# A change to a kernel

A Trainium2 kernel in raw Bass. Each change is traced through the code before it is run; then its result is given, and at the end why.

## The inputs

From the reference program:

~~~python
D_MODEL = 1024
BATCH = 1
SEQ = 256
DEPTH = 1
N_MEM = 256
D_LRU = D_MODEL // 2
LRU_BLOCKS = 8
LRU_BLOCK_DIM = D_LRU // LRU_BLOCKS
CONV_WIDTH = 4
LRU_C = 8.0
D_ATTN = D_MODEL - D_LRU
ATTN_HEADS = 8
ATTN_HEAD_DIM = D_ATTN // ATTN_HEADS
MOBA_BLOCK = 256
MOBA_TOPK = 3
MOBA_Q_CHUNK = 16
D_IN = 2 * D_LRU + 3 * D_ATTN
CROSS_HEADS = 4
CROSS_HEAD_DIM = D_MODEL // CROSS_HEADS
PEER_KEYS = 128
PEER_EXPERTS = PEER_KEYS * PEER_KEYS
PEER_HEADS = 8
PEER_TOPK = 16
PEER_QDIM = 256
PEER_HALF = PEER_QDIM // 2
PEER_TOKEN_CHUNK = 128
PEER_V_SCALE = 0.5
EPS = 1e-6
NEG = -1e30
kernel_name = "hymba_rglru_moba_peer_block"
_drawn_inputs = setup_inputs
def setup_inputs(seed: int = 0) -> dict:
    key = jax.random.key(seed)
    ks = jax.random.split(key, 32)
    def normal(k, shape, scale):
        return jax.random.normal(k, shape, jnp.float32) * scale
    def gain(k, shape):
        return 1.0 + normal(k, shape, 0.02)
    L = DEPTH
    u_a = jax.random.uniform(ks[8], (L, D_LRU), jnp.float32, minval=0.9, maxval=0.999)
    p_a = u_a ** (1.0 / LRU_C)
    lru_lambda = jnp.log(p_a) - jnp.log1p(-p_a)
    return {
        "x": normal(ks[0], (BATCH, SEQ, D_MODEL), 1.0),
        "mem": normal(ks[1], (BATCH, N_MEM, D_MODEL), 1.0),
        "ln_mix_g": gain(ks[2], (L, D_MODEL)),
        "w_in": normal(ks[3], (L, D_MODEL, D_IN), D_MODEL ** -0.5),
        "conv_w": normal(ks[4], (L, CONV_WIDTH, D_LRU), CONV_WIDTH ** -0.5),
        "conv_b": normal(ks[5], (L, D_LRU), 0.01),
        "lru_wa": normal(ks[6], (L, LRU_BLOCKS, LRU_BLOCK_DIM, LRU_BLOCK_DIM), LRU_BLOCK_DIM ** -0.5),
        "lru_ba": normal(ks[7], (L, D_LRU), 0.01),
        "lru_wx": normal(ks[9], (L, LRU_BLOCKS, LRU_BLOCK_DIM, LRU_BLOCK_DIM), LRU_BLOCK_DIM ** -0.5),
        "lru_bx": normal(ks[10], (L, D_LRU), 0.01),
        "lru_lambda": lru_lambda,
        "gn_lru_g": gain(ks[11], (L, D_LRU)),
        "gn_attn_g": gain(ks[12], (L, D_ATTN)),
        "w_out": normal(ks[13], (L, D_MODEL, D_MODEL), D_MODEL ** -0.5),
        "ln_cross_g": gain(ks[14], (L, D_MODEL)),
        "ln_mem_g": gain(ks[15], (L, D_MODEL)),
        "w_cq": normal(ks[16], (L, D_MODEL, D_MODEL), D_MODEL ** -0.5),
        "w_ck": normal(ks[17], (L, D_MODEL, D_MODEL), D_MODEL ** -0.5),
        "w_cv": normal(ks[18], (L, D_MODEL, D_MODEL), D_MODEL ** -0.5),
        "w_co": normal(ks[19], (L, D_MODEL, D_MODEL), D_MODEL ** -0.5),
        "ln_ffn_g": gain(ks[20], (L, D_MODEL)),
        "peer_wq": normal(ks[21], (L, D_MODEL, PEER_HEADS * PEER_QDIM), D_MODEL ** -0.5),
        "peer_subkeys": normal(ks[22], (L, PEER_HEADS, 2, PEER_KEYS, PEER_HALF), PEER_HALF ** -0.5),
        "peer_u": normal(ks[23], (L, PEER_EXPERTS, D_MODEL), D_MODEL ** -0.5),
        "peer_v": normal(ks[24], (L, PEER_EXPERTS, D_MODEL), PEER_V_SCALE),
        "ln_final_g": gain(ks[25], (D_MODEL,)),
    }
def setup_inputs(seed=0):
    import zlib
    import numpy as np
    out = dict(_drawn_inputs(seed))
    spreads = {}
    factors = {'lru_ba': 8.0,
     'lru_bx': 6.934,
     'gn_lru_g': 2.789,
     'ln_cross_g': 7.406,
     'ln_mem_g': 6.05,
     'ln_final_g': 7.841,
     'ln_ffn_g': 8.0}
    for name, (base, spread) in spreads.items():
        noise = np.random.default_rng([zlib.crc32(name.encode()), seed]).standard_normal(out[name].shape)
        drawn = base * np.exp(spread * noise) if base else spread * noise
        out[name] = __import__('jax').numpy.asarray(drawn.astype(out[name].dtype))
    for name, factor in factors.items():
        out[name] = (out[name] * factor).astype(out[name].dtype)
    return out
~~~

## The kernel

This version passes the check below. Parts that the changes do not touch are left out, as marked.

~~~python
from contextlib import ExitStack
import concourse.bass as bass
from concourse import mybir
F32 = mybir.dt.float32
F32R = mybir.dt.float32r
U32 = mybir.dt.uint32
ALU = mybir.AluOpType
ACT = mybir.ActivationFunctionType
X = mybir.AxisListType.X
XY = mybir.AxisListType.XY
ds = bass.ds
P = 128
T, D = 256, 1024
TT, DC = T // P, D // P
LC = 4
HEADS, DH = 8, 64
CHEADS, CDH = 4, 256
PH, TOPK, KEYS = 8, 16, 128
CONV = 4
EPS = 1e-6
NEG = -1e30
LOWEST = -3.0e38
WCOL = 256
PAR = {}
_at = 0
for _name, _n in (("ln_mix", DC), ("ln_mem", DC), ("ln_cross", DC), ("ln_ffn", DC), ("gn_lru", LC), ("gn_attn", LC), ("ln_final", DC),
                  ("conv_w", CONV * LC), ("conv_b", LC), ("ba", LC), ("bx", LC), ("lam", LC)):
    PAR[_name] = (_at, _n)
    _at += _n
NPAR = _at
UNITS = ([("w_in", WCOL * i, "cols") for i in range(8)] + [("w_in", WCOL * i, "rows") for i in range(8, 10)]
         + [("w_ck", WCOL * i, "cols") for i in range(4)] + [("w_cv", WCOL * i, "rows") for i in range(3)]
         + [("w_out", WCOL * i, "groups") for i in range(4)] + [("w_cv", WCOL * 3, "rows")]
         + [("w_cq", WCOL * i, "cols") for i in range(4)] + [("w_co", WCOL * i, "rows") for i in range(4)]
         + [("w_pq", WCOL * i, "cols") for i in range(8)])
U_LRU, U_GATE, U_Q, U_K, U_V, U_CK, U_CV, U_OUT, U_CV3, U_CQ, U_CO, U_PQ = 0, 2, 4, 6, 8, 10, 14, 17, 21, 22, 26, 30
NU = len(UNITS)
WRAW = 4
POOL_LOW = (U_CQ, U_PQ)
ACT_SCALED = ((2, 1), (3, 0))
DVE_EVAC = set(range(U_OUT, U_CV3)) | set(range(U_CO, U_PQ))
GRP = 4
NS = 32
DT = T - NS
HT = P - 2 * NS
OT = 32
NGRP = OT // GRP
WT = P + HT
NSD = NS * PH * TOPK // P
FMA0, NVG = 34, 3
NZERO = 6
WBK = 2
NWB = KEYS // WBK
SETS = ((0, 0, 64, 8), (0, 64, 64, 8), (1, 0, 32, 4), (1, 32, 32, 4))
BATCHES = ((0, 0, 1), (0, 1, 3), (0, 3, 5), (0, 5, PH), (1, 0, PH))
EARLY = 2
PARTS0 = 14
HALVES = 0
WEAVE = 92
ROUTE0 = 95
def build(nc, x, mem, par, wa, wx, w, keys_t, u_t, v, wmap, adump, xres, out):
    ctx = ExitStack()
    with ctx:
        base = 16512
        def at(name, off, shape, dt=F32):
            return nc.alloc_sbuf_tensor_at(name, [P] + shape, dt, offset=base + off)
        def sem(name):
            return ctx.enter_context(nc.semaphore(name))
        K = 1024
        act_s = at("act_s", 0, [KEYS, NS])
        act_w = at("act_w", 16 * K, [KEYS, DT])
        vg = at("vg", 0, [NVG, D])
        acc_s = at("acc_s", 12 * K, [D])
        fin = at("fin", 16 * K, [DC, T])
        ysq = at("ysq", 24 * K, [DC, T])
        rst = at("rst", 32 * K, [T])
        xr = at("xr", 128 * K, [TT, D])
        xt = at("xt", 136 * K, [DC, 2, T], F32R)
        raw = at("raw", 152 * K, [2, 2, D])
        hl = at("hl", 168 * K, [2, 2, D], F32R)
        hl2 = at("hl2", 128 * K, [2, D], F32R)
        hl3v = at("hl3v", 136 * K, [2, D], F32R)
        xr2 = at("xr2", 144 * K, [TT, D])
        m = 184 * K
        ident = at("ident", m, [P]); m += 512
# ... lines 86 to 94 left out
        mask = at("mask", m, [3 * P])
        krow = at("krow", m, [TT, 3, P])
        zeros = at("zeros", m + 4 * K, [512])
        oh_i = at("oh_i", m, [2, GRP, P])
        oh_j = at("oh_j", m + 4 * K, [2, GRP, P])
        m += 8 * K
        kt3 = at("kt3", m, [3, OT])
        gate_s = at("gate_s", m + 384, [NSD])
        idx_v = at("idx_v", m + 512, [NSD], U32)
        idx_a = at("idx_a", m + 640, [NSD], U32)
        late = at("late", m + 768, [2, OT])
# ... lines 106 to 110 left out
        candw = at("candw", m + K, [256])
        eq = at("eq", m, [2, TOPK, TOPK])
        rwork = at("rwork", m + 2 * K, [P])
        topv = at("topv", m + 2 * K + 512, [3, TOPK])
        topi = at("topi", m + 2 * K + 704, [3, TOPK], U32)
        posu = at("posu", m + 2 * K + 896, [2, TOPK], U32)
        dest = at("dest", m + 3 * K + 512, [PH * TOPK])
        m += 4 * K + 512
        gate = at("gate", m, [WT]); m += 768
# ... lines 120 to 128 left out
        qct = at("qct", 72 * K, [DC, T])
        keys = at("keys", 80 * K, [2 * PH, KEYS])
        xs = at("xs", 88 * K, [TT, D])
        pbuf = at("pbuf", 88 * K, [2, 512])
        ptr = at("ptr", 92 * K, [2, 512])
        mixt = at("mixt", 96 * K, [DC, 2, T], F32R)
        oct_ = at("oct", 96 * K, [DC, 2, T], F32R)
        qpt = at("qpt", 96 * K, [2 * PH, T])
        kct = at("kct", 112 * K, [DC, T])
        bd = at("bd", 120 * K, [2, LC, P])
# ... lines 139 to 144 left out
        def flat(ap):
            return ap.rearrange("p a b -> p (a b)")
        bank = [ctx.enter_context(nc.psum_tensor(f"bank{i}", [P, 512], F32)) for i in range(4, 8)]
        acc = ctx.enter_context(nc.psum_tensor("acc", [P, 4, 512], F32))
        SS, RS = 0, 16
        ND = 32
        SP = 48
        QS = 96
        WARM = 104
        GS = 72
# ... lines 155 to 189 left out
        def pcol(name, c, n=1):
            o = PAR[name][0] + c
            return pars[:, o:o + n]
        def rows(ap):
            return ap.rearrange("(t p) d -> p t d", p=P)
        wd = {n: a.rearrange("(c p) n -> p c n", p=P) for n, a in w.items()}
        vd = v.rearrange("(i q j) d -> q i j d", i=KEYS, j=2)
        SCB, TRB, OUB = 0, 2, 3
        def wsplit(eng, u):
            if u in POOL_LOW:
                eng.wait_ge(s_wlp, POOL_LOW.index(u) + 1)
            else:
                eng.wait_ge(s_wl, u + 1 - sum(1 for k in POOL_LOW if k < u))
        def wevac(eng, u):
            if u in (U_CV3 - 1, U_PQ - 1):
                eng.wait_ge(s_res, TT if u < U_CQ else 2 * TT)
            elif u in DVE_EVAC:
                eng.wait_ge(s_wevd, sum(1 for k in DVE_EVAC - {U_CV3 - 1} if k <= u))
            else:
                eng.wait_ge(s_weva, sum(1 for k in range(u + 1) if k not in DVE_EVAC))
        def norm_count(n, t):
            return TT * n + t + 1 + (n > 1)
        def part_key(n):
            return -(-3 * (n - PARTS0 + 1) // 2) - 1
        def set_ranks(ap, k):
            o = PH * sum(nr for _, _, _, nr in SETS[:k])
            return ap[:, o:o + PH * SETS[k][3]].rearrange("p (h r) -> p h r", h=PH)
        def batch_key(b):
            t, h0, h1 = BATCHES[b]
            return part_key(4 * (PH * t + h1) - 1)
        def eslot(k, part, second):
            return (hl[:, 0], hl[:, 1], hl2, hl3v if second else hl3u)[k][:, part]
        wz = wmap.rearrange("(p a n) o -> p a (n o)", p=P, n=512)
        wm = wmap.rearrange("(i j t) o -> i j (t o)", i=KEYS, t=WT)
        def ubank(j):
            return bank[j % 4] if j < WEAVE else bank[j % 2]
        def group_token(g):
            return HT + OT - GRP * (g + 1)
        def wslots(p):
            return (whl if p % 4 < 2 else whl2)[:, 2 * (p % 2):2 * (p % 2) + 2]
        def fma_step(c):
            return FMA0 + c * (KEYS - 4 - FMA0) // NSD
        ones_sq = iota
        def vbank(c):
            return acc[:, c] if c < 4 else bank[c - 4]
        def placed(j):
            return GRP * max(0, min(NGRP, (j - ROUTE0) // 2 + 1))
        block = ctx.enter_context(nc.Block())
        @block.sync
        def _(sp):
# ... lines 240 to 244 left out
            def unit(u):
                name, c0, _ = UNITS[u]
                if u >= WRAW:
                    wsplit(sp, u - WRAW)
                sp.dma_start(wraw[:, u % WRAW], wd[name][:, :, c0:c0 + WCOL]).then_inc(s_wr[u % WRAW], 16)
# ... lines 250 to 254 left out
            for k, src in enumerate((wa, wx)):
                for half in range(2):
                    q = slice(64 * half, 64 * half + 64)
                    sp.dma_start(bd[q, k, :, q], src[half::2].rearrange("m d e -> d m e")).then_inc(s_bd, 16)
            for u in range(WRAW, NU):
                unit(u)
# ... lines 261 to 272 left out
            def dump(j0, j1):
                sp.wait_ge(s_ua, j1)
                sp.dma_start(ad[:, j0:j1], act_s[:, j0:j1]).then_inc(s_ad, 16)
# ... lines 276 to 282 left out
            for k in range(4):
                sp.wait_ge(s_ul, KEYS - 4 + k + 1)
                sp.dma_start(raw[:, k // 2, k % 2], vd[k // 2][:, k % 2]).then_inc(s_raw[k], 16)
            sp.wait_ge(s_rt, TT * PH)
            for k, (_, _, _, nr) in enumerate(SETS):
                sp.wait_ge(s_sca[k], 16 * nr * PH)
            def weights(p):
                if p >= 2:
                    sp.wait_ge(s_A, p - 1)
                sp.dma_start(wblk[:, p % 2], wm[:, WBK * p:WBK * p + WBK]).then_inc(s_wb[p % 2], 16)
# ... lines 293 to 307 left out
        def _(pool):
# ... lines 309 to 326 left out
            nc.gpsimd.memset(cx[:, :, 0:CONV - 1], 0.0).then_inc(s_const, 1)
            def add(dst, src):
                return nc.gpsimd.tensor_tensor(dst, dst, src, ALU.add)
            pool.wait_ge(s_gss, 1)
            add(r_[:, 0], r_[:, 1]).then_inc(s_gad, 1)
            add(r_[:, 2], r_[:, 3]).then_inc(s_gad, 1)
            pool.wait_ge(s_gad, 2)
            add(r_[:, 0], r_[:, 2]).then_inc(s_gad, 1)
            for c in range(1, LC):
                pool.wait_ge(s_gss, 1 + c + 1)
                pool.wait_ge(s_gad, 2 + c)
                add(i_[:, 0], i_[:, c]).then_inc(s_gad, 1)
            for u in POOL_LOW:
                pool.wait_ge(s_wh, u + 1)
# ... lines 341 to 343 left out
            for b, (t, h0, h1) in enumerate(BATCHES):
                pool.wait_ge(s_gr, b + 1)
                for h in range(h0, h1):
                    for k in (2 * t, 2 * t + 1):
# ... lines 348 to 350 left out
                        for r in range(nr):
                            nc.gpsimd.indirect_dma_start(
                                out=wmap, out_offset=bass.IndirectOffsetOnAxis(ap=set_ranks(widx, k)[:, h, r:r + 1], axis=0),
                                in_=set_ranks(gate, k)[:, h, r:r + 1], in_offset=None, compute_op=ALU.add).then_inc(s_sca[k], 16)
            def weigh(b, q):
                aw = act_w[:, ds(b * WBK, WBK), 0:WT]
                nc.gpsimd.tensor_tensor(aw, aw, wblk[:, q], ALU.mult).then_inc(s_A, 1)
# ... lines 358 to 367 left out
            for c in range(NSD):
                if c >= NVG:
                    pool.wait_ge(s_fma, c - NVG + 1)
                nc.gpsimd.indirect_dma_start(out=vg[:, c % NVG], out_offset=None, in_=v,
                                             in_offset=bass.IndirectOffsetOnAxis(ap=idx_v[:, c:c + 1], axis=0)).then_inc(s_vg[c % NVG], 16)
        @block.scalar
        def _(act):
            def w_high(u):
                act.wait_ge(s_wr[u % WRAW], 16 * (u // WRAW + 1))
                if u >= 2:
                    act.wait_ge(s_wmm, u - 1)
                nc.scalar.activation(wsp[:, u % 2, 0], wraw[:, u % WRAW], ACT.Copy).then_inc(s_wh, 1)
            def unit(u):
                if u + 2 < NU:
                    w_high(u + 2)
                if u not in DVE_EVAC:
                    take_out(u)
            def take_out(u):
                act.wait_ge(s_wmm, u + 1)
                dst = unit_dst(u)
                for k in range(2):
                    last = nc.scalar.activation(dst(k), acc[:, 2 * (u % 2) + k, 0:WCOL], ACT.Copy)
                last.then_inc(s_weva, 1)
            def warm_sqrt():
                nc.scalar.activation(stat[:, WARM + 1:WARM + 2], stat[:, WARM:WARM + 1], ACT.Sqrt)
            def tile_deviation(n, t):
                act.wait_ge(s_var, norm_count(n, t))
                nc.scalar.activation(stat[:, RS + 2 * n + t:RS + 2 * n + t + 1], stat[:, SS + 2 * n + t:SS + 2 * n + t + 1],
                                     ACT.Sqrt).then_inc(s_std, 1)
            def squares(n, t, src, junk):
                nc.scalar.activation(junk[:, t], src[:, t], ACT.Square,
                                     accum_out=stat[:, SS + 2 * n + t:SS + 2 * n + t + 1]).then_inc(s_sq, 1)
            def split0(c0, c1):
                return nc.scalar.activation(wsp[:, 0, 0, c0:c1], wraw[:, 0, c0:c1], ACT.Copy)
            def t_high(k, gain, dst):
                for c in range(DC):
                    if c % 2 == 0:
                        act.wait_ge(s_tr, 4 * k + c // 2 + 1)
                    nc.scalar.activation(dst[:, c, 0], bank[c // 2][:, T * (c % 2):T * (c % 2) + T], ACT.Copy,
                                         scale=pcol(gain, c)).then_inc(s_th, 1)
            def unit_dst(u):
                def cols(dst, u0):
                    return lambda k: dst[:, 2 * (u - u0) + k]
                def token_rows(dst, u0):
                    return lambda k: dst[:, k, WCOL * (u - u0):WCOL * (u - u0) + WCOL]
                if u < U_GATE:
                    return lambda k: cx[:, 2 * u + k, CONV - 1:]
                for u1, f, dst, u0 in ((U_Q, cols, gel, U_GATE), (U_K, cols, qt, U_Q), (U_V, cols, ktt, U_K),
                                       (U_CK, token_rows, v_sb, U_V), (U_CV, cols, kct, U_CK), (U_OUT, token_rows, vc, U_CV), (U_CQ, token_rows, vc, U_CV3 - 3),
                                       (U_CO, cols, qct, U_CQ), (NU, cols, qpt, U_PQ)):
                    if u < u1:
                        return f(dst, u0)
# ... lines 420 to 466 left out
            def group_high(c):
                src, gain = (a_, "gn_lru") if c < LC else (ya, "gn_attn")
                nc.scalar.activation(mixt[:, c, 0], src[:, c % LC], ACT.Copy, scale=pcol(gain, c % LC)).then_inc(s_gh, 1)
            def softmax_exp(n, scale, widths, src):
                slot = n % 2
                st = ND + 6 * slot
                act.wait_ge(s_mx, n + 1)
                o = 0
                for t, wdt in enumerate(widths):
                    last = nc.scalar.activation(pbuf[:, slot, o:o + wdt], src[:, o:o + wdt], ACT.Exp, scale=scale,
                                                bias=stat[:, st + t:st + t + 1], accum_out=stat[:, st + 2 + t:st + 3 + t])
                    o += wdt
                last.then_inc(s_ex, 1)
            def probs_t(n, cols):
                slot = n % 2
                act.wait_ge(s_pt, n + 1)
                if n >= 2:
                    act.wait_ge(s_pv, n - 1)
                nc.scalar.activation(ptr[:, slot, 0:cols], bank[TRB][:, 0:cols], ACT.Copy).then_inc(s_pe, 1)
            def head_group(c):
                act.wait_ge(s_pve, 2 * c + 2)
                group_high(LC + c)
                nc.scalar.activation(i_[:, c], ya[:, c], ACT.Square).then_inc(s_gss, 1)
# ... lines 490 to 508 left out
            def residual_units(u0, n):
                def quarter(t, q):
                    c = QS + 4 * t + q
                    return nc.scalar.activation(xs[:, t, WCOL * q:WCOL * q + WCOL], xr[:, t, WCOL * q:WCOL * q + WCOL],
                                                ACT.Square, accum_out=stat[:, c:c + 1])
# ... lines 514 to 519 left out
                for t in range(TT):
                    act.wait_ge(s_res, TT * (n - 2) + t + 1)
                    quarter(t, 3).then_inc(s_sq, 1)
                    tile_deviation(n, t)
                    if n == 2 and t == 0:
                        w_high(U_CQ)
                    if (n, t) in ACT_SCALED:
# ... lines 527 to 529 left out
            def after_norm(u, k, gain):
                act.wait_ge(s_wr[(u + 2) % WRAW], 16 * ((u + 2) // WRAW + 1))
                act.wait_ge(s_wmm, u + 1)
                nc.scalar.activation(wsp[:, u % 2, 0, 0:4], wraw[:, (u + 2) % WRAW, 0:4], ACT.Copy)
                t_high(k, gain, xt)
                nc.scalar.activation(wsp[:, u % 2, 0, 4:8], wraw[:, (u + 2) % WRAW, 4:8], ACT.Copy).then_inc(s_wh, 1)
# ... lines 536 to 538 left out
            def cross_exp(h):
                n = HEADS + h
                softmax_exp(n, CDH ** -0.5, (T, T), bank[SCB + n % 2])
            def cross_out(h):
                act.wait_ge(s_pv, HEADS + h + 1)
                nc.scalar.activation(oct_[:, 2 * h:2 * h + 2, 0], bank[OUB][:].rearrange("p (c t) -> p c t", c=2),
                                     ACT.Copy).then_inc(s_gh, 1)
# ... lines 546 to 562 left out
            residual_units(U_CO, 3)
            after_norm(U_PQ - 1, 3, "ln_ffn")
            sr = srow[:].rearrange("p (t h) a k -> p t h (a k)", t=TT)
            def key_rows(h):
                act.wait_ge(s_ks, h + 1)
                nc.scalar.activation(sr[:, :, h], bank[h % 4][:].rearrange("p (t n) -> p t n", t=TT), ACT.Copy).then_inc(s_ke, 1)
            def gate_exp(b):
                t, h0, h1 = BATCHES[b]
                act.wait_ge(s_rt, PH * t + h1)
                ex = krow[:, t, 2, TOPK * h0:TOPK * h1]
                nc.scalar.activation(ex, ex, ACT.Exp).then_inc(s_ge, 1)
            def split_high(k, landed, free, ready, second=False):
                if landed is not None:
                    act.wait_ge(s_raw[k], landed)
                if free is not None:
                    act.wait_ge(*free)
                nc.scalar.activation(eslot(k, 0, second), raw[:, k // 2, k % 2], ACT.Copy).then_inc(ready, 1)
            def gelu(j):
                act.wait_ge(s_um, j + 1)
                n = placed(j)
                nc.scalar.activation(act_w[:, j, 0:DT - n], ubank(j)[:, 0:DT - n], ACT.Gelu)
                if n:
                    if j >= ROUTE0 + 2:
                        act.wait_ge(s_fx, j - ROUTE0 - 1)
                    nc.scalar.activation(late[:, j % 2, 0:n], ubank(j)[:, DT - n:DT], ACT.Gelu)
                nc.scalar.activation(act_s[:, j], ubank(j)[:, DT:T], ACT.Gelu).then_inc(s_ua, 1)
            def onehots_j(g):
                t0, slot = group_token(g) - HT, g % 2
                if g >= 2:
                    act.wait_ge(s_gm, g - 1)
                for k in range(GRP):
                    last = nc.scalar.activation(oh_j[:, slot, k], iota[:], ACT.Square, scale=-1.0,
                                                bias=kt3[:, 1, t0 + k:t0 + k + 1])
                last.then_inc(s_ojq, 1)
                act.wait_ge(s_ojq, g + 1)
                nc.scalar.activation(oh_j[:, slot], oh_j[:, slot], ACT.Relu, scale=-1.0, bias=ones[:, 0:1]).then_inc(s_oja, 1)
            for u in range(U_PQ, NU):
                take_out(u)
                if u + 2 < NU:
                    w_high(u + 2)
                if u < NU - 1:
                    key_rows(u - U_PQ)
                if u == U_PQ + 2:
                    gate_exp(0)
                if u == U_PQ + 5:
                    act.wait_ge(s_pv, HEADS + CHEADS)
                if u > U_PQ + 5:
                    split_high(u - U_PQ - 6, 16, None, s_uh)
            split_high(2, 16, (s_xd, 16), s_uh)
            key_rows(PH - 1)
            split_high(3, 16, None, s_uh)
            gate_exp(1)
            act.wait_ge(s_zero, 16 * NZERO)
            def a_high(p):
                act.wait_ge(s_A, p + 1)
                nc.scalar.activation(wslots(p)[:, :, 0], act_w[:, 2 * p:2 * p + 2], ACT.Copy).then_inc(s_Wh, 1)
            exps = EARLY
            for j in range(KEYS):
                gelu(j)
                landed = 16 * ((j + 4) // 4 + 1)
                if j < KEYS - 4:
                    split_high(j % 4, landed, (s_um, j + 1), s_uh)
                elif j < KEYS - 1:
                    split_high(j % 4, landed, (s_um, j + 1), s_vh, second=True)
                if exps < len(BATCHES) and j == batch_key(exps) + 2:
                    gate_exp(exps)
                    exps += 1
                if j == WEAVE:
                    act.wait_ge(s_kt, 1)
                    nc.scalar.activation(kt3[:], bank[2][:, 0:3 * P].rearrange("p (a t) -> p a t", a=3)[:, :, HT:HT + OT], ACT.Copy).then_inc(s_kte, 1)
                    act.wait_ge(s_kte, 1)
                if j + 2 in range(ROUTE0, ROUTE0 + 2 * NGRP, 2):
                    onehots_j((j + 2 - ROUTE0) // 2)
# ... lines 636 to 643 left out
            for j in range(KEYS - 4):
                split_high(j % 4, 16 * (KEYS // 4 + (j + 4) // 4 + 1), (s_vm, j + 1), s_vh, second=True)
                if j % 2 and (j + 7) // 2 < NWB:
                    a_high((j + 7) // 2)
            warm_sqrt()
# ... lines 649 to 658 left out
        def _(dve):
            V = nc.vector
            chain = [0]
            def link(ins):
                chain[0] += 1
                ins.then_inc(s_dve, 1)
                dve.wait_ge(s_dve, chain[0])
            def w_low(u):
                dve.wait_ge(s_wh, u + 1)
                V.tensor_tensor(wsp[:, u % 2, 1], wraw[:, u % WRAW], wsp[:, u % 2, 0].bitcast(F32), ALU.subtract).then_inc(s_wl, 1)
            def unit(u):
                if u + 2 < NU:
                    w_low(u + 2)
            def tile_norm(n, t, src, dst):
                dve.wait_ge(s_sq, TT * n + t + 1 if n < 2 else 2 * TT + 5 * (n - 2) + 3 + t + 1)
                ss = stat[:, SS + 2 * n + t:SS + 2 * n + t + 1]
                if n >= 2:
                    link(V.tensor_reduce(ss, stat[:, QS + 4 * t:QS + 4 * t + 4], X, ALU.add))
                V.tensor_scalar(ss, ss, 1.0 / D, EPS, ALU.mult, ALU.add).then_inc(s_var, 1)
                dve.wait_ge(s_std, norm_count(n, t))
                rd = stat[:, RS + 2 * n + t:RS + 2 * n + t + 1]
                if (n, t) in ACT_SCALED:
                    V.reciprocal(rd, rd).then_inc(s_rcp, 1)
                else:
                    link(V.reciprocal(rd, rd))
                    V.tensor_scalar(dst[:, t], src[:, t], rd, None, ALU.mult).then_inc(s_xs, 1)
            def t_low(k, gain, dst):
                for c in range(DC):
                    dve.wait_ge(s_th, DC * k + c + 2 - c % 2)
                    V.scalar_tensor_tensor(dst[:, c, 1], bank[c // 2][:, T * (c % 2):T * (c % 2) + T], pcol(gain, c),
                                           dst[:, c, 0].bitcast(F32), ALU.mult, ALU.subtract).then_inc(s_tl, 1)
            V.memset(stat[:, WARM:WARM + 1], 1.0).then_inc(s_warm, 1)
            for t in range(TT):
# ... lines 692 to 696 left out
            def split0(c0, c1):
                return V.tensor_tensor(wsp[:, 0, 1, c0:c1], wraw[:, 0, c0:c1], wsp[:, 0, 0, c0:c1].bitcast(F32), ALU.subtract)
# ... lines 699 to 708 left out
            for s in range(1, CONV):
                dve.wait_ge(s_cv, LC * s)
                for mch in range(LC):
                    V.scalar_tensor_tensor(cv_[:, mch], cx[:, mch, s:s + T], pcol("conv_w", LC * s + mch), cv_[:, mch],
                                           ALU.mult, ALU.add).then_inc(s_cv, 1)
            t_low(1, "ln_mem", memt)
            unit(2)
# ... lines 716 to 736 left out
            link(V.tensor_tensor(r_[:], a_[:], a_[:], ALU.mult))
            V.scalar_tensor_tensor(th_[:], r_[:], 1.0, th_[:], ALU.add, ALU.mult).then_inc(s_b2, 1)
            unit(7)
            def normalise(n, widths):
                slot = n % 2
                st = ND + 6 * slot
                dve.wait_ge(s_ex, n + 1)
                link(V.reciprocal(stat[:, st + 4:st + 6], stat[:, st + 2:st + 4]))
                o = 0
                for t, wdt in enumerate(widths):
                    last = V.tensor_scalar(pbuf[:, slot, o:o + wdt], pbuf[:, slot, o:o + wdt], stat[:, st + 4 + t:st + 5 + t],
                                           None, ALU.mult)
                    o += wdt
                last.then_inc(s_pn, 1)
            def masked_max(h):
                slot = h % 2
                dve.wait_ge(s_sc, h + 1)
                if h >= 2:
                    dve.wait_ge(s_pt, h - 1)
                link(V.scalar_tensor_tensor(pbuf[:, slot, 0:3 * P], bank[SCB + slot][:, 0:3 * P], DH ** -0.5, mask[:],
                                            ALU.mult, ALU.add))
                V.tensor_reduce(stat[:, ND + 6 * slot:ND + 6 * slot + 1], pbuf[:, slot, 0:P], X, ALU.max, negate=True)
                V.tensor_reduce(stat[:, ND + 6 * slot + 1:ND + 6 * slot + 2], pbuf[:, slot, P:3 * P], X, ALU.max,
                                negate=True).then_inc(s_mx, 1)
            def head_out(h):
                half = slice(64 * (h % 2), 64 * (h % 2) + 64)
                dve.wait_ge(s_pv, h + 1)
                V.tensor_copy(ya[half, h // 2], bank[OUB][half, 0:T]).then_inc(s_pve, 1)
# ... lines 765 to 775 left out
            def group_low(c):
                src, gain = (a_, "gn_lru") if c < LC else (ya, "gn_attn")
                dve.wait_ge(s_gh, c + 1)
                V.scalar_tensor_tensor(mixt[:, c, 1], src[:, c % LC], pcol(gain, c % LC), mixt[:, c, 0].bitcast(F32),
                                       ALU.mult, ALU.subtract).then_inc(s_gl, 1)
# ... lines 781 to 798 left out
            dve.wait_ge(s_gmm, 1)
            V.tensor_scalar(stat[:, SS + 12:SS + 16], bank[OUB][:, T:T + 4], 1.0 / 512, EPS, ALU.mult, ALU.add).then_inc(s_var, 1)
            dve.wait_ge(s_std, 5)
            rs = stat[:, RS + 12:RS + 16]
            link(V.reciprocal(rs, rs))
            def out_residual(u, t):
                c0 = WCOL * (u - U_OUT)
                xc = xr[:, t, c0:c0 + WCOL]
                for g in range(2):
                    last = V.scalar_tensor_tensor(xc, acc[:, 2 * (u % 2) + t, WCOL * g:WCOL * g + WCOL],
                                                  rs[:, 2 * g + t:2 * g + t + 1], xc, ALU.mult, ALU.add)
                    if g == 0:
                        link(last)
                return last
            def cross_residual(u, t):
                c0 = WCOL * (u - U_CO)
                xc = xr[:, t, c0:c0 + WCOL]
                return V.tensor_tensor(xc, acc[:, 2 * (u % 2) + t, 0:WCOL], xc, ALU.add)
# ... lines 817 to 832 left out
            def cross_max(h):
                n = HEADS + h
                st = ND + 6 * (n % 2)
                dve.wait_ge(s_sc, n + 1)
                link(V.tensor_reduce(stat[:, st:st + 2], bank[SCB + n % 2][:].rearrange("p (t k) -> p t k", t=TT), X, ALU.max))
                dve.wait_ge(s_pt, n - 1)
                V.tensor_scalar(stat[:, st:st + 2], stat[:, st:st + 2], -CDH ** -0.5, None, ALU.mult).then_inc(s_mx, 1)
                normalise(n, (T, T))
            def cross_low(h):
                dve.wait_ge(s_gh, DC + h + 1)
                V.tensor_tensor(oct_[:, 2 * h:2 * h + 2, 1], bank[OUB][:].rearrange("p (c t) -> p c t", c=2),
                                oct_[:, 2 * h:2 * h + 2, 0].bitcast(F32), ALU.subtract).then_inc(s_cl, 1)
# ... lines 845 to 857 left out
            t_low(3, "ln_ffn", xt)
            unit(U_PQ - 1)
            def split_low(k, ready, have, second=False):
                dve.wait_ge(*have)
                V.tensor_tensor(eslot(k, 1, second), raw[:, k // 2, k % 2], eslot(k, 0, second).bitcast(F32),
                                ALU.subtract).then_inc(ready, 1)
            def split_low_halves(k, ready, have):
                dve.wait_ge(*have)
                for n in range(2):
                    q = slice(512 * n, 512 * n + 512)
                    last = V.tensor_tensor(eslot(k, 1, False)[:, q], raw[:, k // 2, k % 2, q], eslot(k, 0, False)[:, q].bitcast(F32),
                                           ALU.subtract)
                last.then_inc(ready, 1)
            def best16(src, work, k):
                link(V.max(topv[:, k, 0:8], src))
                link(V.match_replace(work, topv[:, k, 0:8], src, LOWEST))
                link(V.max(topv[:, k, 8:16], work))
                V.max_index(topi[:, k, 0:8], topv[:, k, 0:8], src)
                link(V.max_index(topi[:, k, 8:16], topv[:, k, 8:16], work))
            def route_part(n, part):
                t, h = n // PH, n % PH
                if part < 2:
                    if part == 0 and t == 0:
                        dve.wait_ge(s_ke, h + 1)
                    best16(srow[:, PH * t + h, part], rwork[:], part)
                elif part == 2:
                    link(V.tensor_tensor(cand[:].rearrange("p (a b) -> p a b", a=TOPK),
                                         topv[:, 0].unsqueeze(2).broadcast_to([P, TOPK, TOPK]),
                                         topv[:, 1].unsqueeze(1).broadcast_to([P, TOPK, TOPK]), ALU.add))
                    best16(cand[:], candw[:], 2)
                else:
                    V.tensor_scalar(posu[:, 0], topi[:, 2], 4, None, ALU.logical_shift_right)
                    link(V.tensor_scalar(posu[:, 1], topi[:, 2], 15, None, ALU.bitwise_and))
                    link(V.tensor_tensor(eq[:].rearrange("p a k b -> p (a k) b"),
                                         flat(posu[:]).unsqueeze(2).broadcast_to([P, 2 * TOPK, TOPK]),
                                         iota[:, 0:TOPK].unsqueeze(1).broadcast_to([P, 2 * TOPK, TOPK]), ALU.is_equal))
                    link(V.tensor_tensor(eq[:], eq[:], topi[:, 0:2].unsqueeze(2).broadcast_to([P, 2, TOPK, TOPK]), ALU.mult))
                    ks = slice(TOPK * h, TOPK * h + TOPK)
                    link(V.tensor_reduce(krow[:, t, 0:2, ks], eq[:], X, ALU.add))
                    V.tensor_scalar(krow[:, t, 2, ks], topv[:, 2], topv[:, 2, 0:1], None, ALU.subtract).then_inc(s_rt, 1)
            def sparse_rows(dst, src):
                nr = NSD // PH
                to, fr = (a.rearrange("p (h k) -> p h k", h=PH) for a in (dst[:], src[:]))
                for r in range(TOPK // nr):
                    last = V.tensor_copy(to[NS * r:NS * r + NS], fr[P - NS:P, :, nr * r:nr * r + nr])
                link(last)
            def gates(b):
                t, h0, h1 = BATCHES[b]
                n, ks = h1 - h0, slice(TOPK * h0, TOPK * h1)
                link(V.scalar_tensor_tensor(dest[:, ks], krow[:, t, 0, ks], float(KEYS), krow[:, t, 1, ks], ALU.mult, ALU.add))
                if t == 1:
                    sparse_rows(idx_v, dest)
                link(V.tensor_scalar(dest[:, ks], dest[:, ks], float(WT), tcol[:, t:t + 1], ALU.mult, ALU.add))
                dve.wait_ge(s_ge, b + 1)
                ex = krow[:, t, 2, ks].rearrange("p (h k) -> p h k", k=TOPK)
                to = dest[:, ks].rearrange("p (h k) -> p h k", k=TOPK)
                gs = stat[:, GS:GS + n]
                link(V.tensor_reduce(gs, ex, X, ALU.add))
                link(V.reciprocal(gs, gs))
                link(V.tensor_tensor(ex, ex, gs.unsqueeze(2).broadcast_to([P, n, TOPK]), ALU.mult))
                if t == 1:
                    sparse_rows(gate_s, krow[:, t, 2])
                    link(V.tensor_scalar(idx_a[:], idx_v[:], float(NS), tcol[:, 2:3], ALU.mult, ALU.add))
                for k in (2 * t, 2 * t + 1):
                    _, t0, nt, nr = SETS[k]
                    for r in range(TOPK // nr):
                        p, src, rs = slice(nt * r, nt * r + nt), slice(t0, t0 + nt), slice(nr * r, nr * r + nr)
                        V.tensor_copy(set_ranks(gate, k)[p, h0:h1], ex[src, :, rs])
                        last = V.tensor_copy(set_ranks(widx, k)[p, h0:h1], to[src, :, rs])
                last.then_inc(s_gr, 1)
            def onehots_i(g):
                t0, slot = group_token(g) - HT, g % 2
                if g >= 2:
                    dve.wait_ge(s_gm, g - 1)
                for k in range(GRP):
                    c = t0 + k
                    last = V.tensor_scalar(oh_i[:, slot, k], iota[:], kt3[:, 0, c:c + 1], kt3[:, 2, c:c + 1],
                                           ALU.is_equal, ALU.mult)
                last.then_inc(s_oi, 1)
            def place(g):
                dve.wait_ge(s_gm, g + 1)
                j0, c = ROUTE0 + 2 * g, P + group_token(g)
                dve.wait_ge(s_ua, j0)
                w = bank[2 + g % 2][:].rearrange("p (t j) -> p j t", t=GRP)
                aw = act_w[:, :, c:c + GRP]
                V.tensor_copy(aw[:, j0:KEYS], w[:, j0:KEYS])
                V.tensor_tensor(aw[:, 0:j0], w[:, 0:j0], aw[:, 0:j0], ALU.mult).then_inc(s_gw, 1)
            def late_gelu(j):
                n = placed(j)
                dve.wait_ge(s_gw, n // GRP)
                dve.wait_ge(s_ua, j + 1)
                V.tensor_tensor(act_w[:, j, DT - n:DT], act_w[:, j, DT - n:DT], late[:, j % 2, 0:n], ALU.mult).then_inc(s_fx, 1)
            def route_parts(p0, p1):
                for p in range(p0, p1):
                    route_part(p // 4, p % 4)
            for r in range(P // NS):
                q = slice(NS * r, NS * r + NS)
                last = V.tensor_scalar(tcol[q, 2:3], tcol[q, 0:1], float(-NS * r), None, ALU.add)
            link(last)
            V.tensor_scalar(sel[:], iota[:, 0:NS], tcol[:, 2:3], None, ALU.is_equal)
            for u in range(U_PQ, NU - 2):
                unit(u)
                if u == U_PQ + 3:
                    gates(0)
                    route_parts(6, 7)
                else:
                    p0 = 2 * (u - U_PQ) - (u > U_PQ + 3)
                    route_parts(p0, p0 + 2)
            route_parts(11, 12)
            split_low(0, s_ul, (s_uh, 1))
            route_parts(12, PARTS0)
            for k in (1, 2, 3):
                split_low(k, s_ul, (s_uh, k + 1))
            gates(1)
            dve.wait_ge(s_zero, 16 * NZERO)
            def a_low(p):
                dve.wait_ge(s_Wh, p + 1)
                V.tensor_tensor(wslots(p)[:, :, 1], act_w[:, 2 * p:2 * p + 2], wslots(p)[:, :, 0].bitcast(F32), ALU.subtract).then_inc(s_Wl, 1)
            def weigh(p):
                dve.wait_ge(s_wb[p % 2], 16 * (p // 2 + 1))
                aw = act_w[:, 2 * p:2 * p + 2, 0:WT]
                V.tensor_tensor(aw, aw, wblk[:, p % 2], ALU.mult).then_inc(s_A, 1)
            def sparse_fma(c):
                if c == 0:
                    dve.wait_ge(s_ag, 16 * NSD)
                    V.tensor_tensor(w_s[:], gate_s[:], aw_s[:], ALU.mult).then_inc(s_ws, 1)
                    dve.wait_ge(s_ws, 1)
                dve.wait_ge(s_vg[c % NVG], 16 * (c // NVG + 1))
                w = w_s[:, c:c + 1]
                if c:
                    dve.wait_ge(s_fma, c)
                    V.scalar_tensor_tensor(acc_s[:], vg[:, c % NVG], w, acc_s[:], ALU.mult, ALU.add).then_inc(s_fma, 1)
                else:
                    V.tensor_scalar(acc_s[:], vg[:, 0], w, None, ALU.mult).then_inc(s_fma, 1)
            parts, batches = PARTS0, EARLY
            for j in range(KEYS):
                if HALVES <= j < KEYS - 4:
# ... lines 995 to 997 left out
                elif j < KEYS - 1:
                    split_low(j % 4, s_vl, (s_vh, j + 5 - KEYS), second=True)
                if batches < len(BATCHES) and j == batch_key(batches) + 4:
                    gates(batches)
                    batches += 1
                if parts < 4 * TT * PH and j == part_key(parts):
                    route_part(parts // 4, parts % 4)
                    parts += 1
# ... lines 1006 to 1020 left out
            for j in range(KEYS - 4):
                if j % 2 and (j + 7) // 2 < NWB:
                    weigh((j + 7) // 2)
                split_low(j % 4, s_vl, (s_vh, j + 5), second=True)
                if j % 2 == 0 and 4 <= (j + 6) // 2 < NWB:
                    a_low((j + 6) // 2)
                if c < NSD and j == fma_step(c):
                    sparse_fma(c)
                    c += 1
            for c in range(DC):
                dve.wait_ge(s_ysp, c + 1)
                dve.wait_ge(s_yc, c + 1)
                V.tensor_tensor(fin[:, c, NS:T], vbank(c)[:, 0:DT], fin[:, c, NS:T], ALU.add).then_inc(s_ya, 1)
            dve.wait_ge(s_fd, 1)
            link(V.reciprocal(rst[:], rst[:]))
# ... lines 1036 to 1038 left out
        def _(pe):
            def transposes(n, src, busy=0, u=0):
                for t in range(TT):
                    if t and busy:
                        wevac(pe, u - 2)
                        keep_busy(busy, acc[:, 2 * (u % 2)], ident[:])
                    pe.wait_ge(s_xs, TT * n + t + 1)
                    for c in range(DC):
                        o = T * (c % 2) + P * t
                        last = pe.transpose(bank[c // 2][:, o:o + P], src[:, t, P * c:P * c + P], ident[:])
                        if t == 1 and c % 2:
                            last.then_inc(s_tr, 1)
            def unit(u, xin, fresh=None, part=(0, DC)):
                if u == 0:
                    pe.wait_ge(s_w0l, 1)
                elif part[0] == 0:
                    wsplit(pe, u)
                    if u >= 2:
                        wevac(pe, u - 2)
                kind = UNITS[u][2]
                wh, wl = wsp[:, u % 2, 0], wsp[:, u % 2, 1]
                for k in range(2):
                    q = slice(P * k, P * k + P)
                    groups = ((0, LC), (LC, DC)) if kind == "groups" else ((0, DC),)
                    for g, (c0, c1) in enumerate(groups):
                        dst = acc[:, 2 * (u % 2) + k, WCOL * g:WCOL * g + WCOL]
                        for c in range(max(c0, part[0]), min(c1, part[1])):
                            if u == 0 and k == 0 and c == 4:
                                pe.wait_ge(s_wl, 1)
                            if fresh and k == 0:
                                pe.wait_ge(fresh[0], fresh[1] + c + 1)
                            if kind == "cols":
                                ops = ((wh[:, c, q], xin[:, c, 0]), (wh[:, c, q], xin[:, c, 1]), (wl[:, c, q], xin[:, c, 0]))
                            else:
                                ops = ((xin[:, c, 0, q], wh[:, c]), (xin[:, c, 0, q], wl[:, c]), (xin[:, c, 1, q], wh[:, c]))
                            for n, (a, b) in enumerate(ops):
                                last = pe.matmul(dst, a, b, start=(c == c0 and n == 0), stop=(c == c1 - 1 and n == 2))
                    if k == 0 and u in (U_CV3 - 1, U_PQ - 1):
                        last.then_inc(s_t0, 1)
                if part[1] == DC:
                    last.then_inc(s_wmm, 1)
            def scores(h):
                half = slice(64 * (h % 2), 64 * (h % 2) + 64)
                b = bank[SCB + h % 2]
                if h >= 2:
                    pe.wait_ge(s_mx, h - 1)
                pe.matmul(b[:, 0:P], qt[half, h // 2, 0:P], ktt[half, h // 2, 0:P], start=True, stop=True)
                pe.matmul(b[:, P:3 * P], qt[half, h // 2, P:2 * P], ktt[half, h // 2, :], start=True, stop=True).then_inc(s_sc, 1)
            def probs_t(h):
                pe.wait_ge(s_pn, h + 1)
                if h >= 1:
                    pe.wait_ge(s_pe, h)
                p = pbuf[:, h % 2]
                pe.transpose(bank[TRB][:, 0:P], p[:, 0:P], ident[:])
                pe.transpose(bank[TRB][:, P:2 * P], p[:, P:2 * P], ident[:])
                pe.transpose(bank[TRB][:, 2 * P:3 * P], p[:, 2 * P:3 * P], ident[:]).then_inc(s_pt, 1)
            def head_pv(h):
                half = slice(64 * (h % 2), 64 * (h % 2) + 64)
                pe.wait_ge(s_pe, h + 1)
                if h >= 1:
                    pe.wait_ge(s_pve, h)
                vh = slice(DH * h, DH * h + DH)
                pe.matmul(bank[OUB][half, 0:T], v_sb[:, 0, vh], ptr[:, h % 2, 0:T], start=True, stop=False)
                pe.matmul(bank[OUB][half, P:T], v_sb[:, 1, vh], ptr[:, h % 2, T:T + P], start=False, stop=True).then_inc(s_pv, 1)
            def keep_busy(n, dst, src):
                for _ in range(n):
                    pe.matmul(dst[:, 0:P], src, src, start=True, stop=True, skip_group_check=True)
# ... lines 1106 to 1150 left out
            def cross_scores(h):
                n = HEADS + h
                b = bank[SCB + n % 2]
                pe.wait_ge(s_ex, n - 1)
                for t in range(TT):
                    for c in range(2):
                        last = pe.matmul(b[:, T * t:T * t + T], qct[:, 2 * h + c, P * t:P * t + P], kct[:, 2 * h + c, :],
                                         start=(c == 0), stop=(c == 1))
                last.then_inc(s_sc, 1)
            def cross_probs_t(h):
                n = HEADS + h
                pe.wait_ge(s_pn, n + 1)
                pe.wait_ge(s_pe, n)
                for t in range(TT):
                    for k in range(TT):
                        last = pe.transpose(bank[TRB][:, T * k + P * t:T * k + P * t + P], pbuf[:, n % 2, T * t + P * k:T * t + P * k + P],
                                            ident[:])
                last.then_inc(s_pt, 1)
            def cross_pv(h):
                n = HEADS + h
                pe.wait_ge(s_pe, n + 1)
                if h:
                    pe.wait_ge(s_cl, h)
                for c in range(2):
                    for k in range(TT):
                        d0 = CDH * h + P * c
                        last = pe.matmul(bank[OUB][:, T * c:T * c + T], vc[:, k, d0:d0 + P], ptr[:, n % 2, T * k:T * k + T],
                                         start=(k == 0), stop=(k == TT - 1))
                last.then_inc(s_pv, 1)
# ... lines 1180 to 1210 left out
            def key_scores(h):
                wevac(pe, U_PQ + h)
                if h >= 4:
                    pe.wait_ge(s_ke, h - 3)
                for t in range(TT):
                    for a in range(2):
                        c = T * t + KEYS * a
                        last = pe.matmul(bank[h % 4][:, c:c + KEYS], qpt[:, 2 * h + a, P * t:P * t + P], keys[:, 2 * h + a],
                                         start=True, stop=True)
                last.then_inc(s_ks, 1)
            for u in range(U_PQ + 1, NU):
                unit(u, xt, part=(0, LC))
                key_scores(u - U_PQ - 1)
                unit(u, xt, part=(LC, DC))
            def u_key(slot, dst):
                uh = eslot(slot, 0, False).rearrange("p (c i) -> p c i", c=DC)
                ul = eslot(slot, 1, False).rearrange("p (c i) -> p c i", c=DC)
                for c in range(DC):
                    pe.matmul(dst, uh[:, c], xt[:, c, 0], start=(c == 0), stop=False)
                    pe.matmul(dst, uh[:, c], xt[:, c, 1], start=False, stop=False)
                    last = pe.matmul(dst, ul[:, c], xt[:, c, 0], start=False, stop=(c == DC - 1))
                last.then_inc(s_um, 1)
# ... lines 1233 to 1243 left out
            def route(g):
                slot = g % 2
                pe.wait_ge(s_oi, g + 1)
                pe.wait_ge(s_oja, g + 1)
                if g >= 2:
                    pe.wait_ge(s_gw, g - 1)
                for k in range(GRP):
                    last = pe.matmul(bank[2 + slot][:, P * k:P * k + P], oh_i[:, slot, k], oh_j[:, slot, k], start=True, stop=True)
                last.then_inc(s_gm, 1)
            for j in range(WEAVE, KEYS):
                pe.wait_ge(s_ul, j + 1)
                pe.wait_ge(s_ua, j - 3 if j < WEAVE + 2 else j - 1)
                u_key(j % 4, ubank(j)[:, 0:T])
                if j == WEAVE:
                    pe.wait_ge(s_gr, len(BATCHES))
                    pe.wait_ge(s_ua, WEAVE)
                    for k in range(3):
# ... lines 1261 to 1278 left out
            def v_chunk(k, c):
                vh, vl = eslot(k % 4, 0, True), eslot(k % 4, 1, True)
                ah, al = whl2[:, k % 4, 0], whl2[:, k % 4, 1]
                q = slice(P * c, P * c + P)
                for a, b in ((ah, vh), (al, vh), (ah, vl)):
                    last = pe.matmul(vbank(c)[:, 0:DT], b[:, q], a, start=False, stop=False, skip_group_check=True)
                return last
            def square_sum(c):
                pe.wait_ge(s_fs, c + 1)
                return pe.matmul(acc[:, 0, 0:T], ones_sq[:], ysq[:, c], start=c == 0, stop=c == DC - 1, skip_group_check=True)
            def seed():
                pe.wait_ge(s_xr2, 16)
                for c in range(DC):
                    for t in range(TT):
                        pe.matmul(vbank(c)[:, P * t:P * t + P], xr2[:, t, P * c:P * c + P], ident[:], start=False, stop=False,
                                  skip_group_check=True)
            def sparse_sums():
                pe.wait_ge(s_fma, NSD)
                for c in range(DC):
                    pe.matmul(vbank(c)[:, DT:T], acc_s[:, P * c:P * c + P], sel[:], start=False, stop=False,
                                     skip_group_check=True)
# ... lines 1300 to 1328 left out
def kernel(**inputs):
# ... lines 1330 to 1332 left out
    def chunks(a, n):
        return np.asarray(a).reshape(-1, n, P).transpose(2, 0, 1).reshape(P, -1)
# ... lines 1335 to 1348 left out
    ap = {k: nc.dram_tensor(k, a.shape, mybir.dt.from_np(a.dtype), kind="ExternalInput").ap() for k, a in arrays.items()}
    wmap = nc.dram_tensor("wmap", (KEYS * KEYS * WT, 1), F32, kind="Internal").ap()
    adump = nc.dram_tensor("adump", (KEYS * KEYS * NS, 1), F32, kind="Internal").ap()
    xres = nc.dram_tensor("xres", (T, D), F32, kind="Internal").ap()
    out = nc.dram_tensor("out", (D, T), F32, kind="ExternalOutput").ap()
# ... lines 1354 to 1358 left out
~~~

## The check

Each version is built for the chip and then run in the instruction-level simulator with its race detector on. The run must end, and the outputs must be finite and agree with the reference within bounds. A version can fail by a data race, a semaphore race, a deadlock, NaN or inf, wrong values, a read of memory that it has not written, or a refusal by the build. The simulator fills memory that was never written with NaN and refuses most reads of bytes that still belong to an earlier tile.

## Change 1, to the kernel above

~~~diff
--- before.py
+++ after.py
@@ -52,7 +52,7 @@
 WBK = 2
 NWB = KEYS // WBK
 SETS = ((0, 0, 64, 8), (0, 64, 64, 8), (1, 0, 32, 4), (1, 32, 32, 4))
-BATCHES = ((0, 0, 1), (0, 1, 3), (0, 3, 5), (0, 5, PH), (1, 0, PH))
+BATCHES = ((0, 0, 1), (0, 1, 3), (0, 3, 5), (0, 5, PH), (1, 0, 3), (1, 3, PH))
 EARLY = 2
 PARTS0 = 14
 HALVES = 0
@@ -602,7 +602,7 @@
                     w_high(u + 2)
                 if u < NU - 1:
                     key_rows(u - U_PQ)
-                if u == U_PQ + 2:
+                if u == U_PQ + 1:
                     gate_exp(0)
                 if u == U_PQ + 5:
                     act.wait_ge(s_pv, HEADS + CHEADS)
@@ -895,9 +895,9 @@
                     ks = slice(TOPK * h, TOPK * h + TOPK)
                     link(V.tensor_reduce(krow[:, t, 0:2, ks], eq[:], X, ALU.add))
                     V.tensor_scalar(krow[:, t, 2, ks], topv[:, 2], topv[:, 2, 0:1], None, ALU.subtract).then_inc(s_rt, 1)
-            def sparse_rows(dst, src):
+            def sparse_rows(dst, src, h0, h1):
                 nr = NSD // PH
-                to, fr = (a.rearrange("p (h k) -> p h k", h=PH) for a in (dst[:], src[:]))
+                to, fr = (a.rearrange("p (h k) -> p h k", h=PH)[:, h0:h1] for a in (dst[:], src[:]))
                 for r in range(TOPK // nr):
                     last = V.tensor_copy(to[NS * r:NS * r + NS], fr[P - NS:P, :, nr * r:nr * r + nr])
                 link(last)
@@ -906,7 +906,7 @@
                 n, ks = h1 - h0, slice(TOPK * h0, TOPK * h1)
                 link(V.scalar_tensor_tensor(dest[:, ks], krow[:, t, 0, ks], float(KEYS), krow[:, t, 1, ks], ALU.mult, ALU.add))
                 if t == 1:
-                    sparse_rows(idx_v, dest)
+                    sparse_rows(idx_v, dest, h0, h1)
                 link(V.tensor_scalar(dest[:, ks], dest[:, ks], float(WT), tcol[:, t:t + 1], ALU.mult, ALU.add))
                 dve.wait_ge(s_ge, b + 1)
                 ex = krow[:, t, 2, ks].rearrange("p (h k) -> p h k", k=TOPK)
@@ -916,7 +916,8 @@
                 link(V.reciprocal(gs, gs))
                 link(V.tensor_tensor(ex, ex, gs.unsqueeze(2).broadcast_to([P, n, TOPK]), ALU.mult))
                 if t == 1:
-                    sparse_rows(gate_s, krow[:, t, 2])
+                    sparse_rows(gate_s, krow[:, t, 2], h0, h1)
+                if t == 1 and h1 == PH:
                     link(V.tensor_scalar(idx_a[:], idx_v[:], float(NS), tcol[:, 2:3], ALU.mult, ALU.add))
                 for k in (2 * t, 2 * t + 1):
                     _, t0, nt, nr = SETS[k]
@@ -957,11 +958,11 @@
             V.tensor_scalar(sel[:], iota[:, 0:NS], tcol[:, 2:3], None, ALU.is_equal)
             for u in range(U_PQ, NU - 2):
                 unit(u)
-                if u == U_PQ + 3:
+                if u == U_PQ + 2:
                     gates(0)
-                    route_parts(6, 7)
+                    route_parts(4, 5)
                 else:
-                    p0 = 2 * (u - U_PQ) - (u > U_PQ + 3)
+                    p0 = 2 * (u - U_PQ) - (u > U_PQ + 2)
                     route_parts(p0, p0 + 2)
             route_parts(11, 12)
             split_low(0, s_ul, (s_uh, 1))
~~~

### Trace

1. The diff, hunk by hunk.
 - `BATCHES` splits `(1, 0, PH)` into `(1, 0, 3), (1, 3, PH)`. This touches `s_gr`, `s_ge`, `batch_key` and the Pool scatter loop.
 - Scalar issues `gate_exp(0)` at u == U_PQ+1. This touches `krow` and `s_rt`.
 - `sparse_rows` takes h0, h1 and slices both views to those heads.
 - `gates` calls `sparse_rows(idx_v, dest, h0, h1)` in each t == 1 batch.
 - `gates` fills `gate_s` per batch and computes `idx_a` only when h1 == PH.
 - Vector runs `gates(0)` at u == U_PQ+2 and shifts the part numbers.

2. Batch timing. `part_key(n)` is ceil(3(n-13)/2)-1.
 - Batch 2: n=19, key 8, exp at j=10, gates at 12.
 - Batch 3: n=31, key 26, exp at 28, gates at 30.
 - Batch 4, now (1,0,3): n=43, key 44, exp at 46, gates at 48.
 - Batch 5: n=63, key 74, exp at 76, gates at 78.
 The keys rise, so neither equality test is skipped. PE at WEAVE=92 waits `s_gr >= len(BATCHES)`, now 6, and the sixth increment comes at j=78. That wait is met.

3. Can `gate_exp(4)` deadlock? It waits for `s_rt >= 8+3 = 11`. Part 43 is head 10 part 3, the eleventh increment, and Vector issues it at j=44. Vector waits for `s_ge >= 5` at j=48, and Scalar gives it at j=46 after `gelu(46)`. The u chunk for key 46 is split four steps earlier, at j=42, so PE can reach it. No cycle.

4. The earlier `gate_exp(0)`. On Scalar at u=U_PQ+1 the order is `take_out`, `w_high(U_PQ+3)`, `key_rows(1)`, `gate_exp(0)`, which waits `s_rt >= 1`. Vector at u=U_PQ runs parts 0 and 1 (part 0 needs `s_ke >= 1`). At U_PQ+1 it runs `w_low(U_PQ+3)`, whose high half is already issued, then parts 2 and 3. Part 3 makes `s_rt` 1. At U_PQ+2 Vector needs `w_high(U_PQ+4)`, which Scalar issues after the gate exp and `take_out(U_PQ+2)`. PE unit U_PQ+2 needs only the low half from Vector's u=U_PQ trip. `gates(0)` then finds `s_ge >= 1`. The order is acyclic.

5. Part numbers. The trips give 0,1; 2,3; `gates(0)` with 4; 5,6; 7,8; 9,10; then 11. Each part appears once. Part 4 needs `s_ke >= 2`, given by `key_rows(1)`; part 8 needs 3, given at Scalar's U_PQ+2. `gates(1)` needs heads 1 and 2, complete at part 11. Good.

6. Shapes in `sparse_rows`. NSD is 32, so nr is 4. The destination view is [P,8,4] and the source view [P,8,16]. For (1,0,3) each copy moves [32,3,4] from partitions 96..127 to a 32-row block; for (1,3,8) it moves [32,5,4]. Together they cover all 32 columns. The source slice of `dest` is written for the same heads just above, with `link`. The starts 0, 32, 64 and 96 match the existing form. Legal.

7. Pool scatters. Set 2 has nr=4, with columns 128..159 of `widx`, and set 3 has 160..191. Batch 4 fills heads 0..2 and batch 5 heads 3..7. The total stays 4*8 scatters per set, matching `16 * nr * PH`. The ordering waits at lines 348 to 350 are left out.

8. What happens to `idx_v` and `gate_s` between j=48 and j=78? Before the change they were written only in the last batch, at j=78, after all routing had ended at j=74. Now heads 0..2 are written at j=48, while parts 44..63 still run from j≈46 to 74. So the addresses matter:
 - after `m += 8 * K`: `kt3` at m, `gate_s` at m+384, `idx_v` at m+512, `idx_a` at m+640, `late` at m+768;
 - after the omitted lines: `candw` at m+K, `eq` at m (2048 bytes), `rwork` at m+2K.
 No printed line advances m between these groups. Lines 106 to 110 are left out and could contain an advance, so the aliasing is not proven.

9. Evidence on that gap. `ident` and `gate` carry their own `m +=`, while `kt3` to `late` are laid by offsets from m without one, as are `mask`, `krow` and `oh_i`, which do share bytes. Every member of the `kt3` group is first used, in the passing code, only after the last route part. The group ends exactly at m+K, where `candw` starts. The closing `m += 4 * K + 512` leaves m+3K..m+3K+512 and m+4K..m+4K+512 with no printed owner, so members of this same scratch group probably stand in lines 106 to 110. On the printed offsets `eq` covers `idx_v` and `gate_s`.

10. Following the overlap. Part 3 of head 15 writes `eq` last. `idx_v` columns 0..11 (heads 0..2) lie at eq elements 128..139, which are posu row 0, k=8, b=0..11. That row is a one-hot times `topi`, in fp32. If b=0 matches with key index 57, the word is 57.0, bits 0x42640000, about 1.1e9 read as U32. `gates(5)` rewrites only columns 12..31, so columns 0..11 keep those bits. `gate_s` columns 0..11 lie at eq elements 96..107 and are likewise lost.

11. Consumers. `idx_a` becomes idx_v*32 plus a token offset, far beyond the KEYS*KEYS*NS rows of `adump`. The Pool gather from `v` uses `idx_v` against 16384 rows, and the printed call has no bounds argument. Most partitions have a nonzero word in that row, so an index out of range is near certain if the buffers alias. All writers are Vector instructions ordered by `link`, so this is no race, and no wait depends on the values.

12. Weighing. Semaphores, part numbering, slices and scatter counts close. The one open fault is the early fill of `idx_v` and `gate_s` in routing scratch, which rests on m not moving in lines 106 to 110. If it holds, the first symptom should be an indirect gather outside its tensor; wrong finite values come second. If m does advance there, a pass is expected. The forecast is an out-of-bounds access.

Verdict before the run: it reads memory that it has not written, or goes out of bounds (chance of passing: 33 in 100).

### Result

The version read memory that it had not written, or went out of bounds.

~~~text
RuntimeError: Attempt to read data for sbuf tensor idx_v_78 (id: 35) accessed memory that's potentially conflicting with
  - eq_87 (line 66, 
~~~

## Trying a fix

Steps 8 to 10 found this: `idx_v_78` at m+512 was filled for heads 0..2, then overwritten by `eq_87` at m. The message stops after line 66, which belongs to `eq_87`. With `idx_v` and `gate_s` left at these offsets, the fill must follow the last route part, with unscaled indices rebuilt from `krow`, because `dest` was scaled in place.

~~~diff
--- before.py
+++ after.py
@@ -905,7 +905,9 @@
                 t, h0, h1 = BATCHES[b]
                 n, ks = h1 - h0, slice(TOPK * h0, TOPK * h1)
-                link(V.scalar_tensor_tensor(dest[:, ks], krow[:, t, 0, ks], float(KEYS), krow[:, t, 1, ks], ALU.mult, ALU.add))
-                if t == 1:
-                    sparse_rows(idx_v, dest, h0, h1)
+                final = t == 1 and h1 == PH
+                fs = slice(0, TOPK * PH) if final else ks
+                link(V.scalar_tensor_tensor(dest[:, fs], krow[:, t, 0, fs], float(KEYS), krow[:, t, 1, fs], ALU.mult, ALU.add))
+                if final:
+                    sparse_rows(idx_v, dest, 0, PH)
                 link(V.tensor_scalar(dest[:, ks], dest[:, ks], float(WT), tcol[:, t:t + 1], ALU.mult, ALU.add))
                 dve.wait_ge(s_ge, b + 1)
@@ -916,7 +918,6 @@
                 link(V.reciprocal(gs, gs))
                 link(V.tensor_tensor(ex, ex, gs.unsqueeze(2).broadcast_to([P, n, TOPK]), ALU.mult))
-                if t == 1:
-                    sparse_rows(gate_s, krow[:, t, 2], h0, h1)
-                if t == 1 and h1 == PH:
+                if final:
+                    sparse_rows(gate_s, krow[:, t, 2], 0, PH)
                     link(V.tensor_scalar(idx_a[:], idx_v[:], float(NS), tcol[:, 2:3], ALU.mult, ALU.add))
                 for k in (2 * t, 2 * t + 1):
~~~

`gates(5)` at j=78 now fills all columns of `idx_v` and `gate_s`, after part 63 at j=74 last writes `eq`. Heads 0..2 of `krow` keep their key indices and the gates normalised and linked by `gates(4)`. The two-batch scatter stays, and only the final heads of `dest` are scaled and copied. The remaining risk is a left-out line that reuses `krow` or an ordering fault later in the run, so a pass is likely. Chance of passing: 88 in 100.

The patched version passed the check.

The run confirms that the single late fill clears the refusal; the patched version was not run on a chip. The patch cures the fault and keeps the split batches and the earlier `gate_exp(0)`, giving up the early fill of `idx_v` and `gate_s`. The forecast's "only the final heads of `dest` are scaled and copied" holds for the copies to `widx`; `sparse_rows(idx_v, dest, 0, PH)` copies every head, unscaled. Moving `idx_v` and `gate_s` out of the routing scratch would be another repair, but the left-out lines may own the bytes that look free, so the printed code does not show where they could go.

## Why change 1 failed

The deciding rule comes from the message and the check: most reads of bytes that a later-written tensor owns are refused, this read of `idx_v` included. Before the change, one fill in the last batch, after part 63 had written the scratch for the last time, protected these bytes.

By the code a chip would be harmed too (not run), because `eq` values would serve as expert indices and gates.

The trace in hindsight. The forecast was right. Step 8 decided it by setting the early fill against the shared offsets, and step 10 followed it to the surviving columns. Step 12 is false in "the first symptom should be an indirect gather outside its tensor". The refusal is a read of `idx_v` conflicting with `eq`, and Vector's `idx_a` computation reads `idx_v` before any printed gather does. Steps 8 and 9 rested on left-out lines that might have moved `m`; the message settles that doubt. Step 10's key index 57 is an example, and step 11's "near certain" range overrun was not run. The patched version keeps the split batches, the earlier `gate_exp(0)` and the new part order, so the closures in steps 2 to 5 and 7 agree with its pass.

To carry over. When a once-only step is split so that part of its output is written earlier, compare the output's byte range with scratch still in use until the read, and check that inputs recomputed later have not been overwritten in place.
